# Traces of eight batched matrix products, from float32 inputs, in bf16

A Trainium2 kernel in Tile, and a series of changes to it. Each change is traced through the code, then its result is given.

For each of eight batches the kernel loads `a` as bf16, with GpSimd DMAs but for 128 rows of `a[0]`, transposes it on TensorE through three two-bank PSUM slots in 26 tiles, and copies the tiles into `at` on ScalarE and VectorE. For the first seven batches VectorE multiplies `at` by the loaded `b` in two `multiply_reduce` calls, each leaving a per-partition partial in `sums`. For the last batch the work is shared: TensorE accumulates blocks in `trace_ps`, VectorE fills columns of `late`, and matmuls with `ones` add the partials over partitions. Inside one critical section the order between engines comes from hand-written semaphores, among them `moved` for loads of `a`, `free` and `made` for slots, `product` for finished products, and `added`, `early`, `parts` and `summed` for the tail.

## The reference

~~~python
import numpy as np
def setup_inputs():
    B, N = 8, 2176
    return {
        "a": np.random.randn(B, N, N).astype(np.float32),
        "b": np.random.randn(B, N, N).astype(np.float32),
    }
def reference(a, b):
    prod = np.matmul(a, b)
    traces = np.diagonal(prod, axis1=1, axis2=2).sum(axis=-1)
    return traces.astype(np.float32)
import numpy as _np_drawn
_drawn = setup_inputs
def setup_inputs():
    _np_drawn.random.seed(228853995)
    return _drawn()
~~~

## The kernel

This version passes the check below.

~~~python
from contextlib import ExitStack
import concourse.bass as bass
import concourse.tile as tile
from concourse import mybir
from concourse._compat import with_exitstack
class Counted:
    def __init__(self, nc, name):
        self.sem, self.count = nc.alloc_semaphore(name), 0
    def by(self, ins, n=1):
        ins.then_inc(self.sem, n)
        self.count += n
        return self.count
@with_exitstack
def kernel_body(
    ctx: ExitStack,
    tc: tile.TileContext,
    a: bass.AP,
    b: bass.AP,
    out: bass.AP,
):
    nc = tc.nc
    P = 128
    BATCH, N, N2 = a.shape
    assert N == N2 and N % P == 0
    NT = N // P
    SIX, FIVE = 6, 5
    TWICE = 2 * SIX
    assert TWICE + FIVE == NT
    LAST = BATCH - 1
    bf16 = mybir.dt.bfloat16
    f32 = mybir.dt.float32
    MUL, ADD = mybir.AluOpType.mult, mybir.AluOpType.add
    SLOTS = 3
    HALF = 8 * P
    const = ctx.enter_context(tc.tile_pool(name="const", bufs=1))
    big = ctx.enter_context(tc.tile_pool(name="big", bufs=1))
    psum = ctx.enter_context(tc.tile_pool(name="psum", bufs=1, space=bass.MemoryType.PSUM))
    at = big.tile([P, NT, N], bf16, tag="at")
    a_six = big.tile([P, TWICE, N], bf16, tag="a_six")
    b_six = big.tile([P, TWICE, N], bf16, tag="b_six")
    five = big.tile([P, FIVE, N], bf16, tag="five")
    identity32 = const.tile([P, P], f32, tag="identity32")
    identity16 = const.tile([P, P], bf16, tag="identity16")
    ones = const.tile([P, 1], f32, tag="ones")
    sums = const.tile([P, 2 * LAST], f32, tag="sums")
    late = const.tile([P, 10], f32, tag="late")
    diagonal = const.tile([P, P], bf16, tag="diagonal")
    result = const.tile([P, BATCH], f32, tag="result")
    slots = [psum.tile([P, 8, P], f32, tag=f"aT{k}", name=f"aT{k}") for k in range(SLOTS)]
    trace_ps = psum.tile([P, P], f32, tag="trace")
    total = psum.tile([1, 10], f32, tag="total")
    early_ps = slots[1][:1, 0, 0:2 * LAST]
    groups = [(0, SIX), (SIX * P, SIX), (TWICE * P, FIVE)]
    def tiles_of(rows, start, m):
        words = rows.bitcast(f32)
        dst = at[:, :, start:start + P * m].rearrange("q v (p r) -> q v p r", r=m)
        pairs, singles = [], []
        for first, bm in groups:
            v = first // P
            if bm % 2 == 0:
                for t in range(bm // 2):
                    pairs.append((v + 2 * t, first // 2 + t, bm // 2))
            else:
                singles += [(v + r, first + r, bm) for r in range(bm)]
        for v, c0, step in pairs:
            yield (
                [(f32, r, words[:, r, c0:c0 + step * (P - 1) + 1:step]) for r in range(m)],
                dst[:, v:v + 2, :, :],
                lambda ps: ps[:, 0:m, :].bitcast(bf16).rearrange("q r (p s) -> q s p r", s=2),
            )
        each = 16 // m
        for at0 in range(0, len(singles), each):
            some = singles[at0:at0 + each]
            yield (
                [
                    (bf16, n * m + r, rows[:, r, c0:c0 + step * (P - 1) + 1:step])
                    for n, (_, c0, step) in enumerate(some) for r in range(m)
                ],
                dst[:, some[0][0]:some[0][0] + len(some), :, :],
                lambda ps, k=len(some): ps.bitcast(bf16).rearrange("q a b -> q (a b)")[
                    :, 0:k * m * P
                ].rearrange("q (n r p) -> q n p r", r=m, p=P),
            )
    six_tiles = [
        t for g in range(2)
        for t in tiles_of(a_six[:, g * SIX:(g + 1) * SIX, :], g * SIX * P, SIX)
    ]
    five_tiles = list(tiles_of(five, TWICE * P, FIVE))
    tiles = five_tiles + six_tiles
    EACH, HEAD = len(tiles), len(five_tiles)
    SECOND = HEAD + len(six_tiles) // 2
    on_vector = [n for n in range(EACH) if n % 4 == 3]
    on_scalar = [n for n in range(EACH) if n % 4 != 3]
    def flat(t):
        return t.rearrange("p r k -> p (r k)")
    def six(src):
        return src[0:TWICE * P, :].rearrange("(g p r) k -> p g (r k)", g=2, r=SIX)
    def rows_of(src, start, m, r0, r1):
        return src[start:start + P * m, :].rearrange("(p r) k -> p (r k)", r=m)[:, r0 * N:r1 * N]
    by_twos = "p (g r) k -> p g (r k)"
    def last_b(v):
        if v < TWICE:
            return b_six[:, v, :]
        return five[:, v - TWICE, :]
    class Piece:
        def __init__(self, v0, v1, lo=0, hi=N, parts=((0, P),)):
            self.v0, self.v1, self.lo, self.hi, self.parts = v0, v1, lo, hi, parts
            t, base = (b_six, 0) if v0 < TWICE else (five, TWICE)
            start, m = next((s, m) for s, m in groups if s <= v0 * P < s + m * P)
            r0, r1 = v0 - start // P, v1 - start // P
            assert r1 <= m and (v1 - v0 == 1 or (lo, hi) == (0, N))
            self.dst = flat(t[:, v0 - base:v1 - base, :])[:, lo:hi + (v1 - v0 - 1) * N]
            src = b[LAST, start:start + P * m, :].rearrange("(p r) k -> p (r k)", r=m)
            self.src = src[:, r0 * N + lo:(r1 - 1) * N + hi]
    pieces = [
        Piece(0, 3), Piece(3, 6), Piece(6, 8), Piece(8, 10), Piece(10, 12), Piece(12, 14),
        Piece(14, 15), Piece(15, 16),
        Piece(16, 17, 4 * P, N), Piece(16, 17, P, 4 * P), Piece(16, 17, 0, P),
    ]
    all_rows = [(p.v0, p.v1, 0, N) for p in pieces]
    shares = all_rows[:5] + [(12, 13, 0, N), all_rows[6], (15, 16, HALF, N), (16, 17, 4 * P, 8 * P), None, None]
    WARM = 5
    words, middle = flat(b_six[:, 0:2, :].bitcast(f32)), N // 2
    nc.scalar.dma_start(out=words, in_=rows_of(a[0], TWICE * P, FIVE, 0, 1))
    nc.scalar.copy(out=five[:, 0, :middle], in_=words[:, :middle])
    nc.vector.tensor_copy(out=five[:, 0, middle:], in_=words[:, middle:])
    with tc.tile_critical(no_gpsimd_drain=True) as section:
        def counted(name):
            return Counted(nc, name)
        d_a6, d_a5, d_b6, d_b5 = (counted(f"load_{x}") for x in ("a6", "a5", "b6", "b5"))
        d_half = [counted(f"half{g}") for g in range(2)]
        d_late = [counted(f"late{n}") for n in range(len(pieces))]
        zeros, ready = counted("zeros"), counted("ready")
        moved, made = nc.alloc_semaphore("moved"), nc.alloc_semaphore("made")
        free = [nc.alloc_semaphore(f"free{k}") for k in range(SLOTS)]
        scalar_done, vector_done = counted("scalar_done"), counted("vector_done")
        product, early, added = counted("product"), counted("early"), counted("added")
        parts, summed, resulted = counted("parts"), counted("summed"), counted("resulted")
        stored, idle = counted("stored"), nc.alloc_semaphore("idle")
        gp = nc.gpsimd
        arrivals = []
        def fetch(count, dst, src, opens=0):
            reached = count.by(gp.dma_start(out=dst, in_=src), 16)
            if opens:
                arrivals.append((count.sem, reached, opens))
        for n in range(BATCH):
            if n == 0:
                fetch(d_a5, flat(five[:, 1:FIVE, :]), rows_of(a[0], TWICE * P, FIVE, 1, FIVE), 1)
            else:
                gp.wait_ge(product.sem, 2 * n - 1)
                fetch(d_a5, flat(five), rows_of(a[n], TWICE * P, FIVE, 0, FIVE), 1)
                gp.wait_ge(made, EACH * n)
            if n < LAST:
                fetch(d_a6, a_six.rearrange(by_twos, g=2), six(a[n]), 2)
            else:
                for g in range(2):
                    fetch(
                        d_half[g], flat(a_six[:, g * SIX:(g + 1) * SIX, :]),
                        rows_of(a[n], g * SIX * P, SIX, 0, SIX), 1,
                    )
            if n == 0:
                tc.wait_critical_data_deps()
                gp.wait_ge(zeros.sem, 2)
                for t in (identity32, identity16):
                    ready.by(gp.affine_select(
                        out=t, in_=t, compare_op=mybir.AluOpType.not_equal, fill=1.0, base=0,
                        pattern=[[-1, P]], channel_multiplier=1,
                    ))
            if n < LAST:
                gp.wait_ge(made, EACH * n + HEAD)
                fetch(d_b5, flat(five), rows_of(b[n], TWICE * P, FIVE, 0, FIVE))
                if n:
                    gp.wait_ge(product.sem, 2 * n)
                fetch(d_b6, b_six.rearrange(by_twos, g=2), six(b[n]))
                continue
            gp.wait_ge(product.sem, 2 * n)
            for k, piece in enumerate(pieces):
                if piece.v0 == TWICE:
                    gp.wait_ge(made, EACH * n + HEAD)
                for p0, p1 in piece.parts:
                    fetch(d_late[k], piece.dst[p0:p1], piece.src[p0:p1])
        for _ in range(20):
            gp.sem_inc(idle)
        gp.drain()
        sp = nc.sync
        for sem, reached, opens in arrivals:
            sp.wait_ge(sem, reached)
            sp.sem_inc(moved, opens)
        pe = nc.tensor
        def transposes():
            for n, (moves, _, _) in enumerate(tiles):
                if n in (0, HEAD, SECOND):
                    pe.wait_ge(moved, 1).then_inc(moved, -1)
                ps = slots[n % SLOTS]
                pe.wait_ge(free[n % SLOTS], 1).then_inc(free[n % SLOTS], -1)
                for dtype, place, src in moves:
                    if dtype == f32:
                        last = pe.transpose(ps[:, place, :], src, identity32)
                    else:
                        ps16 = ps.bitcast(bf16).rearrange("q a b -> q (a b)")
                        last = pe.transpose(ps16[:, place * P:(place + 1) * P], src, identity16)
                last.then_inc(made, 1)
        with pe.Fori(0, 2) as turn:
            with pe.If(turn):
                pe.wait_ge(ready.sem, 3)
                for k in range(SLOTS):
                    pe.sem_inc(free[k])
                with pe.Fori(0, BATCH):
                    transposes()
        pe.wait_ge(scalar_done.sem, BATCH)
        pe.wait_ge(vector_done.sem, BATCH)
        work = []
        for k, (piece, share) in enumerate(zip(pieces, shares)):
            v0, v1, lo, hi = share or (0, 0, 0, 0)
            for v in range(piece.v0, piece.v1):
                for c in range(piece.lo, piece.hi, P):
                    if not (v0 <= v < v1 and lo <= c < hi):
                        work.append((k, at[:, v, c:c + P], last_b(v)[:, c:c + P]))
        waited = -1
        for n, (k, x, y) in enumerate(work):
            if k != waited:
                if waited == WARM:
                    held = at[:, pieces[WARM].v1 - 1, 0:8 * P].bitcast(f32)
                    pe.matmul(slots[0][:, 0:4, :], identity32, held, start=True, stop=True)
                pe.wait_ge(d_late[k].sem, d_late[k].count)
                waited = k
            ins = pe.matmul(trace_ps, x, y, start=n == 0, stop=n == len(work) - 1)
        added.by(ins)
        pe.wait_ge(product.sem, 2 * LAST)
        early.by(pe.matmul(early_ps, ones, sums, start=True, stop=True))
        act = nc.scalar
        for n in range(BATCH):
            for t in on_scalar:
                _, dst, view = tiles[t]
                if t == on_scalar[0] and n:
                    act.wait_ge(product.sem, 2 * n)
                act.wait_ge(made, EACH * n + t + 1)
                ins = act.copy(out=dst, in_=view(slots[t % SLOTS]))
                if t != on_scalar[-1]:
                    ins.then_inc(free[t % SLOTS], 1)
                else:
                    scalar_done.by(ins)
        dve = nc.vector
        ready.by(dve.memset(ones, 1.0))
        for t in (identity32, identity16):
            zeros.by(dve.memset(t, 0.0))
        def multiply_reduce(x, y, acc, out=None):
            return dve.tensor_tensor_reduce(
                out=x if out is None else out, in0=x, in1=y, scale=1.0, scalar=0.0,
                op0=MUL, op1=ADD, accum_out=acc,
            )
        for n in range(BATCH):
            for t in on_vector:
                _, dst, view = tiles[t]
                if t == on_vector[0] and n:
                    dve.wait_ge(product.sem, 2 * n)
                dve.wait_ge(made, EACH * n + t + 1)
                ins = dve.tensor_copy(out=dst, in_=view(slots[t % SLOTS]))
                if t != on_vector[-1]:
                    ins.then_inc(free[t % SLOTS], 1)
                else:
                    vector_done.by(ins)
            dve.wait_ge(vector_done.sem, n + 1).then_inc(free[on_vector[-1] % SLOTS], 1)
            dve.wait_ge(scalar_done.sem, n + 1).then_inc(free[on_scalar[-1] % SLOTS], 1)
            if n == LAST:
                continue
            for k, (load, t, v0) in enumerate(((d_b5, five, TWICE), (d_b6, b_six, 0))):
                dve.wait_ge(load.sem, 16 * (n + 1))
                product.by(multiply_reduce(
                    flat(at[:, v0:v0 + t.shape[1], :]), flat(t), sums[:, 2 * n + k:2 * n + k + 1],
                ))
        cols = 0
        for k, share in enumerate(shares):
            if share:
                v0, v1, lo, hi = share
                dve.wait_ge(d_late[k].sem, d_late[k].count)
                t, base = (b_six, 0) if v0 < TWICE else (five, TWICE)
                if v1 - v0 > 1:
                    x = flat(at[:, v0:v1, :])
                    y = flat(t[:, v0 - base:v1 - base, :])
                else:
                    x, y = at[:, v0, lo:hi], last_b(v0)[:, lo:hi]
                parts.by(multiply_reduce(x, y, late[:, cols:cols + 1]))
                cols += 1
        dve.wait_ge(added.sem, 1)
        parts.by(multiply_reduce(identity32, trace_ps, late[:, cols:cols + 1], out=diagonal))
        cols += 1
        dve.wait_ge(early.sem, 1)
        dve.reduce_sum(
            out=result[:1, 0:LAST],
            in_=early_ps.rearrange("o (b n) -> o b n", n=2),
            axis=mybir.AxisListType.X,
        )
        pe.wait_ge(parts.sem, cols)
        summed.by(pe.matmul(total[:, :cols], ones, late[:, :cols], start=True, stop=True))
        dve.wait_ge(summed.sem, 1)
        resulted.by(dve.reduce_sum(
            out=result[:1, LAST:], in_=total[:, :cols], axis=mybir.AxisListType.X,
        ))
        sp.wait_ge(resulted.sem, 1)
        stored.by(sp.dma_start(
            out=out.rearrange("(a b) -> a b", a=1), in_=result[:1, :],
        ), 16)
    landed = gp.to_reg(16)
    awaited = gp.wait_ge(stored.sem, landed).then_inc(stored.sem, 1)
    tc.add_manual_dep(
        awaited.ins, section.name,
        mybir.DependencyInfo(mybir.DependencyClass.NoSync, mybir.DependencyReason.DATA),
    )
_INS = ['a', 'b']
_OUTS = [((8,), 'float32')]
def kernel(**inputs):
    import numpy as _np
    import concourse.bacc as _bacc
    import concourse.tile as _tile
    from concourse import mybir as _mybir
    from concourse.bass_utils import run_bass_kernel_spmd as _run
    nc = _bacc.Bacc("TRN2", target_bir_lowering=False, num_devices=1)
    arrays, args = {}, []
    for name in _INS:
        a = _np.ascontiguousarray(inputs[name])
        if a.dtype.kind in "iu":
            a = a.astype(_np.int64)
        arrays[f"in_{name}_dram"] = a
        args.append(nc.dram_tensor(f"in_{name}_dram", a.shape, _mybir.dt.from_np(a.dtype), kind="ExternalInput").ap())
    for i, (shape, dtype) in enumerate(_OUTS):
        dt = _mybir.dt.from_np(_np.dtype(dtype))
        args.append(nc.dram_tensor(f"out_{i}_dram", shape, dt, kind="ExternalOutput").ap())
    with _tile.TileContext(nc) as tc:
        kernel_body(tc, *args)
    r = _run(nc, [arrays], core_ids=[0])
    got = tuple(r.results[0][f"out_{i}_dram"] for i in range(len(_OUTS)))
    return got[0]
~~~

## The check

Each version is built for the chip and then run in the instruction-level simulator with its race detector on. The run must end, and the outputs must be finite and agree with the reference within bounds. A version can fail by a data race (a PSUM bank conflict among them), a semaphore race, a deadlock, NaN or inf, wrong values, a read of memory that it has not written, or a refusal by the build. The simulator fills memory that was never written with NaN and refuses most reads of bytes that still belong to an earlier tile. Tile gives a tile its slot at its first write; tiles of one tag take their slots in the order in which the code first writes them, while other ready work may be reordered; a deadlock over slots is found when the kernel is built.

## Change 1, to the kernel above

~~~diff
--- before.py
+++ after.py
@@ -48,8 +48,7 @@
     result = const.tile([P, BATCH], f32, tag="result")
     slots = [psum.tile([P, 8, P], f32, tag=f"aT{k}", name=f"aT{k}") for k in range(SLOTS)]
     trace_ps = psum.tile([P, P], f32, tag="trace")
-    total = psum.tile([1, 10], f32, tag="total")
-    early_ps = slots[1][:1, 0, 0:2 * LAST]
+    total = psum.tile([1, 2 * LAST + 10], f32, tag="total")
     groups = [(0, SIX), (SIX * P, SIX), (TWICE * P, FIVE)]
     def tiles_of(rows, start, m):
         words = rows.bitcast(f32)
@@ -227,7 +226,7 @@
             ins = pe.matmul(trace_ps, x, y, start=n == 0, stop=n == len(work) - 1)
         added.by(ins)
         pe.wait_ge(product.sem, 2 * LAST)
-        early.by(pe.matmul(early_ps, ones, sums, start=True, stop=True))
+        early.by(pe.matmul(total[:, 0:2 * LAST], ones, sums, start=True, stop=True))
         act = nc.scalar
         for n in range(BATCH):
             for t in on_scalar:
@@ -288,14 +287,17 @@
         dve.wait_ge(early.sem, 1)
         dve.reduce_sum(
             out=result[:1, 0:LAST],
-            in_=early_ps.rearrange("o (b n) -> o b n", n=2),
+            in_=total[:, 0:2 * LAST].rearrange("o (b n) -> o b n", n=2),
             axis=mybir.AxisListType.X,
         )
         pe.wait_ge(parts.sem, cols)
-        summed.by(pe.matmul(total[:, :cols], ones, late[:, :cols], start=True, stop=True))
+        summed.by(pe.matmul(
+            total[:, 2 * LAST:2 * LAST + cols], ones, late[:, :cols], start=True, stop=True,
+        ))
         dve.wait_ge(summed.sem, 1)
         resulted.by(dve.reduce_sum(
-            out=result[:1, LAST:], in_=total[:, :cols], axis=mybir.AxisListType.X,
+            out=result[:1, LAST:], in_=total[:, 2 * LAST:2 * LAST + cols],
+            axis=mybir.AxisListType.X,
         ))
         sp.wait_ge(resulted.sem, 1)
         stored.by(sp.dma_start(
~~~

The change moves the early batches' sums from a slice of `slots[1]` into the first `2 * LAST` columns of a wider `total`, with the last batch's sums behind them. Two things are to be checked: whether the `start=True` matmul signalling `summed` leaves the early columns of `total` intact, and whether VectorE's read of those columns is ordered against that matmul's write to the same bank.

`total` now has 24 fp32 columns, 96 bytes of one bank, on partition 0. The early matmul writes columns 0 to 13, and the later one writes `total[:, 2 * LAST:2 * LAST + cols]`, columns 14 to 23. The Trainium skill's page "PSUM — Partial Sum Buffer" states that a starting matmul clears written-bits over the bank and leaves other data readable. The early values survive.

VectorE's tail order is: wait on `added`, `multiply_reduce` of `identity32` and `trace_ps`, wait on `early`, then `reduce_sum` over `total[:, 0:2 * LAST]`. Nine shares are not `None`, so that `multiply_reduce` raises `parts` to 10, and `cols` is 10.

After the early matmul TensorE waits only for `pe.wait_ge(parts.sem, cols)` before writing columns 14 to 23. The tenth increment comes from the instruction before the `reduce_sum`, and the `reduce_sum` raises no semaphore. VectorE may therefore be reading the bank while TensorE writes it, in the same quadrant. The same page counts that pair as a collision even on disjoint columns, so this is an unordered access to one bank.

Verdict: it fails with a data race.

Result: the version failed with a data race.

~~~text
PsumBankConflict: PSUM bank conflict (core 0): PE WRITE(total_79) and the earlier DVE READ(total_79) both use PSUM bank 7, partitions 0-31, and nothing orders them: the earlier instruction is DVE instruction #101 and engine PE is only synchronized with DVE instructions through #100. Two engines may not access one 2048-byte PSUM bank within the same 32-partition quadrant at the same time, reads included and whether or not their bytes overlap (here partitions 0-0 on DVE and 0-0 on PE): the bank is one single-ported RAM per partition and the hardware does not arbitrate. On trn2 the NEFF runs to completion and NRT reports TRAINIUM_NC_ERROR_TYPE_PSUM_COLLISION (NRT_EXEC_COMPLETED_WITH_ERR, code 1004), a colliding read can return corrupted data and a colliding Activation or DVE write is mostly dropped; measured for every pairing of a PE write, an Activation read or write and a DVE read or write in one block, clean across quadrants and across banks. Order the two with a semaphore wait, or put them on different banks. (neuron-cc's scheduler fences such pairs, in a pass concourse does not run; Tile serializes the accesses to each PSUM bank.)
[cut]
~~~

## Change 2, to the kernel above

~~~diff
--- before.py
+++ after.py
@@ -143,44 +143,43 @@
             reached = count.by(gp.dma_start(out=dst, in_=src), 16)
             if opens:
                 arrivals.append((count.sem, reached, opens))
-        for n in range(BATCH):
-            if n == 0:
-                fetch(d_a5, flat(five[:, 1:FIVE, :]), rows_of(a[0], TWICE * P, FIVE, 1, FIVE), 1)
-            else:
-                gp.wait_ge(product.sem, 2 * n - 1)
-                fetch(d_a5, flat(five), rows_of(a[n], TWICE * P, FIVE, 0, FIVE), 1)
-                gp.wait_ge(made, EACH * n)
-            if n < LAST:
-                fetch(d_a6, a_six.rearrange(by_twos, g=2), six(a[n]), 2)
-            else:
-                for g in range(2):
-                    fetch(
-                        d_half[g], flat(a_six[:, g * SIX:(g + 1) * SIX, :]),
-                        rows_of(a[n], g * SIX * P, SIX, 0, SIX), 1,
-                    )
-            if n == 0:
-                tc.wait_critical_data_deps()
-                gp.wait_ge(zeros.sem, 2)
-                for t in (identity32, identity16):
-                    ready.by(gp.affine_select(
-                        out=t, in_=t, compare_op=mybir.AluOpType.not_equal, fill=1.0, base=0,
-                        pattern=[[-1, P]], channel_multiplier=1,
-                    ))
-            if n < LAST:
-                gp.wait_ge(made, EACH * n + HEAD)
-                fetch(d_b5, flat(five), rows_of(b[n], TWICE * P, FIVE, 0, FIVE))
-                if n:
-                    gp.wait_ge(product.sem, 2 * n)
-                fetch(d_b6, b_six.rearrange(by_twos, g=2), six(b[n]))
-                continue
-            gp.wait_ge(product.sem, 2 * n)
-            for k, piece in enumerate(pieces):
-                if piece.v0 == TWICE:
+        with gp.Fori(0, 2) as turn, gp.If(turn):
+            for n in range(BATCH):
+                if n == 0:
+                    fetch(d_a5, flat(five[:, 1:FIVE, :]), rows_of(a[0], TWICE * P, FIVE, 1, FIVE), 1)
+                else:
+                    gp.wait_ge(product.sem, 2 * n - 1)
+                    fetch(d_a5, flat(five), rows_of(a[n], TWICE * P, FIVE, 0, FIVE), 1)
+                    gp.wait_ge(made, EACH * n)
+                if n < LAST:
+                    fetch(d_a6, a_six.rearrange(by_twos, g=2), six(a[n]), 2)
+                else:
+                    for g in range(2):
+                        fetch(
+                            d_half[g], flat(a_six[:, g * SIX:(g + 1) * SIX, :]),
+                            rows_of(a[n], g * SIX * P, SIX, 0, SIX), 1,
+                        )
+                if n == 0:
+                    tc.wait_critical_data_deps()
+                    gp.wait_ge(zeros.sem, 2)
+                    for t in (identity32, identity16):
+                        ready.by(gp.affine_select(
+                            out=t, in_=t, compare_op=mybir.AluOpType.not_equal, fill=1.0, base=0,
+                            pattern=[[-1, P]], channel_multiplier=1,
+                        ))
+                if n < LAST:
                     gp.wait_ge(made, EACH * n + HEAD)
-                for p0, p1 in piece.parts:
-                    fetch(d_late[k], piece.dst[p0:p1], piece.src[p0:p1])
-        for _ in range(20):
-            gp.sem_inc(idle)
+                    fetch(d_b5, flat(five), rows_of(b[n], TWICE * P, FIVE, 0, FIVE))
+                    if n:
+                        gp.wait_ge(product.sem, 2 * n)
+                    fetch(d_b6, b_six.rearrange(by_twos, g=2), six(b[n]))
+                    continue
+                gp.wait_ge(product.sem, 2 * n)
+                for k, piece in enumerate(pieces):
+                    if piece.v0 == TWICE:
+                        gp.wait_ge(made, EACH * n + HEAD)
+                    for p0, p1 in piece.parts:
+                        fetch(d_late[k], piece.dst[p0:p1], piece.src[p0:p1])
         gp.drain()
         sp = nc.sync
         for sem, reached, opens in arrivals:
~~~

The change wraps the GpSimd stream of loads, waits and `affine_select` calls in `gp.Fori(0, 2)` with `gp.If(turn)`, and drops the twenty increments of `idle`. Two things are to be checked: whether the wrapped body executes exactly once, so that the load semaphores and `ready` reach their counted values, and whether `tc.wait_critical_data_deps()` still orders the section after the writes before it when called inside the conditional.

`gp.Fori(0, 2)` gives `turn` the values 0 and 1, and `gp.If(turn)` enters the body only at 1. The Python `for n in range(BATCH)` inside is traced once, so each `fetch` is counted once and executed once. `d_a5` reaches 8 * 16 = 128, and `d_b5` and `d_b6` reach 112, VectorE's last wait of 16 * 7. `ready` gets one increment from the `memset` of `ones` and two from `affine_select`, which makes the 3 that TensorE awaits. `idle` is awaited by no line, so its twenty increments held nothing.

The writes before the section go to `b_six[:, 0:2, :]` and `five[:, 0, :]`. In the body, the fetches ahead of `tc.wait_critical_data_deps()` touch `five[:, 1:FIVE, :]` and `a_six` only. The call precedes both `affine_select` instructions on the same pass, so `ready` cannot reach 3 before it is passed.

TensorE reads `five` row 0 only after that. GpSimd refills `five` and `b_six` only after `made` reaches 8, which TensorE raises. VectorE's earlier memsets touch other tiles. Every use of those bytes stays behind the call.

Verdict: it passes the check.

Result: the version passed the check.

## Change 3, to the kernel above

~~~diff
--- before.py
+++ after.py
@@ -233,7 +233,7 @@
             for t in on_scalar:
                 _, dst, view = tiles[t]
                 if t == on_scalar[0] and n:
-                    act.wait_ge(product.sem, 2 * n)
+                    act.wait_ge(product.sem, 3 * n)
                 act.wait_ge(made, EACH * n + t + 1)
                 ins = act.copy(out=dst, in_=view(slots[t % SLOTS]))
                 if t != on_scalar[-1]:
@@ -253,7 +253,7 @@
             for t in on_vector:
                 _, dst, view = tiles[t]
                 if t == on_vector[0] and n:
-                    dve.wait_ge(product.sem, 2 * n)
+                    dve.wait_ge(product.sem, 3 * n)
                 dve.wait_ge(made, EACH * n + t + 1)
                 ins = dve.tensor_copy(out=dst, in_=view(slots[t % SLOTS]))
                 if t != on_vector[-1]:
~~~

The change raises the `product` threshold that ScalarE and VectorE await before the first copy of each later batch from `2 * n` to `3 * n`. Two things are to be checked: whether the threshold ensures that batch `n - 1`'s `multiply_reduce` calls have finished with `at` before it is overwritten, and whether the increments of `product` that can precede each wait reach `3 * n`.

Each batch before the last makes two `multiply_reduce` calls, and each raises `product` by 1. Batches 0 to `n - 1` together give 2 * n, and the last of these is batch `n - 1`'s second read of `at`. Any threshold of 2 * n or more therefore protects `at`, and 3 * n would too if it were reached.

At `n` = 1 the threshold is 3, while `product` stands at 2 after batch 0. The third increment comes from batch 1's first `multiply_reduce`, which stands after VectorE's own wait at tile 3 of batch 1. VectorE is blocked on an instruction of its own queue. ScalarE waits for the same 3 before tile 0 of batch 1.

All 26 tiles of batch 0 were freed, so each slot's `free` is 1. TensorE fills tiles 0, 1 and 2 of batch 1, taking `made` to 29, then needs `free[0]`, whose next increment is that of ScalarE's copy of tile 0. GpSimd waits for `made` at 26 + 8 = 34 before loading `b[1]`, and SyncE waits for batch 2's load behind it. No engine can move.

Verdict: it deadlocks.

Result: the version deadlocked.

~~~text
DeadlockException: Deadlock detected!
simulate(): machine quiescent with 5 timeline(s) still parked — deadlock:
  Core 0: DVE waits for an instruction of its own.
  The program has branches, so an instruction said to be still to come may never run.
  Core 0: DVE is stuck at I-854 (EventSemaphore, just before kernel.py:258): product (Sem126) is 2 and must be >= 3. DVE I-1109 (ISA, kernel.py:248) would add 1, but comes 10 instructions after this wait, on the same engine; 11 more instructions would add to it.
  Core 0: PE is stuck at I-254 (EventSemaphore, just before kernel.py:198): free0 (Sem121) is 0 and must be >= 1. ACT I-547 (TensorCopy, kernel.py:238) would add 1, but comes 1 instruction after I-546, where ACT is stuck; 63 more instructions would add to it.
[cut]
~~~
